# A change to a kernel

A Trainium2 kernel in Tile. Each change is traced through the code before it is run; then its result is given, and at the end why.

## The inputs

From the reference program:

~~~python
D_MODEL = 2048
BATCH = 1
SEQ = 256
DEPTH = 2
CONV_DIM = D_MODEL // 2
CONV_WIDTH = 31
NSA_HEADS = 16
NSA_HEAD_DIM = 64
NSA_KV_HEADS = 4
NSA_GROUP = NSA_HEADS // NSA_KV_HEADS
N_BRANCH = 3
CMP_LEN = 32
CMP_STRIDE = 16
CMP_HIDDEN = 2 * NSA_HEAD_DIM
SEL_LEN = 64
SEL_TOPK = 16
WINDOW = 512
Q_BLOCK = 128
FORCE_BONUS = 1e3
NEG_INF = -1e30
POOL_WINDOWS = (2, 4, 8, 16)
POOL_GROUPS = len(POOL_WINDOWS)
POOL_DIM = D_MODEL // POOL_GROUPS
D_FF = 4 * D_MODEL
EPS = 1e-6
Q_COLS = NSA_HEADS * NSA_HEAD_DIM
KV_COLS = NSA_KV_HEADS * NSA_HEAD_DIM
GATE_COLS = NSA_HEADS * N_BRANCH
IN_COLS = 2 * CONV_DIM + Q_COLS + 2 * N_BRANCH * KV_COLS + GATE_COLS
N_EVEN = (DEPTH + 1) // 2
N_ODD = DEPTH // 2
kernel_name = "hybrid_conv_nsa_pool_block"
_drawn_inputs = setup_inputs
def setup_inputs(seed: int = 0) -> dict:
    key = jax.random.key(seed)
    ks = jax.random.split(key, 24)
    nrm = lambda k, shape, s: jax.random.normal(k, shape, jnp.float32) * s
    dh = NSA_HEAD_DIM
    return {
        "x": nrm(ks[0], (BATCH, SEQ, D_MODEL), 1.0),
        "mix_norm": 1.0 + nrm(ks[1], (DEPTH, D_MODEL), 0.02),
        "mlp_norm": 1.0 + nrm(ks[2], (DEPTH, D_MODEL), 0.02),
        "w_mlp_in": nrm(ks[3], (DEPTH, D_MODEL, D_FF), D_MODEL ** -0.5),
        "w_mlp_out": nrm(ks[4], (DEPTH, D_FF, D_MODEL), D_FF ** -0.5),
        "w_in": nrm(ks[5], (N_EVEN, D_MODEL, IN_COLS), D_MODEL ** -0.5),
        "w_out": nrm(ks[6], (N_EVEN, D_MODEL, D_MODEL), D_MODEL ** -0.5),
        "conv_w": nrm(ks[7], (N_EVEN, CONV_WIDTH, CONV_DIM), CONV_WIDTH ** -0.5),
        "conv_b": nrm(ks[8], (N_EVEN, CONV_DIM), 0.01),
        "conv_ln_g": 1.0 + nrm(ks[9], (N_EVEN, CONV_DIM), 0.02),
        "conv_ln_b": nrm(ks[10], (N_EVEN, CONV_DIM), 0.01),
        "cmp_pos_k": nrm(ks[11], (N_EVEN, CMP_LEN, dh), 0.1),
        "cmp_pos_v": nrm(ks[12], (N_EVEN, CMP_LEN, dh), 0.1),
        "cmp_k_w1": nrm(ks[13], (N_EVEN, CMP_LEN * dh, CMP_HIDDEN), (CMP_LEN * dh) ** -0.5),
        "cmp_k_w2": nrm(ks[14], (N_EVEN, CMP_HIDDEN, dh), CMP_HIDDEN ** -0.5),
        "cmp_v_w1": nrm(ks[15], (N_EVEN, CMP_LEN * dh, CMP_HIDDEN), (CMP_LEN * dh) ** -0.5),
        "cmp_v_w2": nrm(ks[16], (N_EVEN, CMP_HIDDEN, dh), CMP_HIDDEN ** -0.5),
        "pool_w": nrm(ks[17], (N_ODD, POOL_GROUPS, POOL_DIM, POOL_DIM), POOL_DIM ** -0.5),
        "pool_scale": 1.0 + nrm(ks[18], (N_ODD, D_MODEL), 0.02),
        "final_norm": 1.0 + nrm(ks[19], (D_MODEL,), 0.02),
    }
def setup_inputs(seed=0):
    import zlib
    import numpy as np
    out = dict(_drawn_inputs(seed))
    spreads = {}
    factors = {'mix_norm': 3.814,
     'conv_b': 20.045,
     'conv_ln_g': 22.73,
     'conv_ln_b': 52.198,
     'cmp_pos_k': 8.0,
     'pool_scale': 17.466,
     'final_norm': 8.496,
     'mlp_norm': 7.187,
     'cmp_pos_v': 7.582}
    for name, (base, spread) in spreads.items():
        noise = np.random.default_rng([zlib.crc32(name.encode()), seed]).standard_normal(out[name].shape)
        drawn = base * np.exp(spread * noise) if base else spread * noise
        out[name] = __import__('jax').numpy.asarray(drawn.astype(out[name].dtype))
    for name, factor in factors.items():
        out[name] = (out[name] * factor).astype(out[name].dtype)
    return out
~~~

## The kernel

This version passes the check below. Parts that the changes do not touch are left out, as marked.

~~~python
from contextlib import ExitStack
import numpy as np
import concourse.bass as bass
import concourse.tile as tile
from concourse import mybir
from concourse._compat import with_exitstack
F32 = mybir.dt.float32
F32R = mybir.dt.float32r
AF = mybir.ActivationFunctionType
ALU = mybir.AluOpType
AX = mybir.AxisListType.X
PSUM = bass.MemoryType.PSUM
P = 128
S = 256
D = 2048
FF = 8192
KT = D // P
CONV = 1024
CW = 31
HEADS = 16
DH = 64
NCMP = 15
EPS = 1e-6
NEG = -1e30
AHEAD_DMA = 2
AHEAD_SPLIT = 2
RAW_BUFS = 3
PLAIN = 3
WARM = 4
RATE_GLU, RATE_KV, RATE_Q, RATE_O = 1.5, 1.3, 2.2, 1.5
W_BUFS = 3
O_ORDER = ((0, 0), (1, 0), (0, 1), (1, 1), (2, 0), (2, 1), (3, 0), (3, 1))
V_MIX0, V_MIX1, V_MLP0, V_MLP1, V_CB, V_LNG, V_LNB, V_PK, V_PV, V_PS, V_GF = 0, 16, 32, 48, 64, 72, 80, 88, 104, 120, 136
POOL_W = (2, 4, 8, 16)
class Weights:
    def __init__(self, tc, nc, pool, src, n):
        self.nc, self.pool, self.src, self.n = nc, pool, src, n
        self.raw, self.parts = {}, {}
        self.loaded = self.split = self.used = 0
        self.done, self.cut, self.lead, self.work = 0.0, 2, 0, self.pieces()
    def load(self, pieces=1):
        t = self.pool.tile([P, D], F32, tag="raw", bufs=RAW_BUFS, name="wraw")
        n = D // pieces
        for i in range(pieces):
            self.nc.sync.dma_start(t[:, i * n:(i + 1) * n], self.src[self.loaded, :, i * n:(i + 1) * n])
            yield
        self.raw[self.loaded] = t
        self.loaded += 1
    def load_to(self, k):
        while self.loaded <= min(k, self.n - 1):
            for _ in self.load():
                pass
    def pieces(self):
        nc = self.nc
        while self.split < self.n:
            if self.split >= PLAIN:
                raw = self.raw.pop(self.split)
                hi = self.pool.tile([P, D], F32R, tag="whi", bufs=W_BUFS, name="whi")
                lo = self.pool.tile([P, D], F32R, tag="wlo", bufs=W_BUFS, name="wlo")
# ... lines 60 to 73 left out
    def advance(self, k):
        while self.split < self.n and self.split + self.done < k:
            next(self.work)
    def quarter(self, q):
        self.advance(self.used + AHEAD_SPLIT - 1 + (q + 1) / 4)
    def next(self, k=4):
        u = self.used
        self.used += 1
        self.load_to(u + AHEAD_SPLIT + AHEAD_DMA)
        self.advance(u + AHEAD_SPLIT + self.lead)
        parts = (self.raw.pop(u),) if u < PLAIN else self.parts.pop(u)
        return [t.rearrange("p (k f) -> p k f", k=k) for t in parts]
@with_exitstack
def trunk(ctx: ExitStack, tc: tile.TileContext, a: dict, out: bass.AP, dump: dict | None = None):
# ... lines 88 to 90 left out
    const = ctx.enter_context(tc.tile_pool(name="const", bufs=1, side="left"))
    wpool = ctx.enter_context(tc.tile_pool(name="wpool", bufs=1, side="left"))
    act = ctx.enter_context(tc.tile_pool(name="act", bufs=1, side="left"))
    mm = nc.tensor.matmul
    W = Weights(tc, nc, wpool, a["ws"], a["ws"].shape[0])
    xraw = act.tile([P, KT, S], F32, tag="xr", bufs=1, name="xraw")
    vec = const.tile([P, a["vec"].shape[1]], F32, name="vec")
# ... lines 98 to 105 left out
    ident = const.tile([P, P], F32, name="ident")
    nc.scalar.dma_start(ident, a["ident"])
    identr = const.tile([P, P], F32R, name="identr")
    neg_half = const.tile([P, 2], F32, name="neg_half")
    nc.vector.memset(neg_half, -0.5)
    onesm = const.tile([P, P], F32, name="onesm")
    nc.vector.memset(onesm, 1.0 / CONV)
    def rms(ss, scale=1.0 / D):
        ms = const.tile([P, 2], F32, tag="ms", bufs=2, name="ms")
        nc.vector.tensor_scalar(ms, ss, scale, EPS, op0=ALU.mult, op1=ALU.add)
        r = const.tile([P, 2], F32, tag="r", bufs=2, name="r")
        nc.gpsimd.tensor_tensor(r, ms, neg_half, op=ALU.pow)
        return r
    def transpose(out, src):
        n = src.shape[0]
        nc.tensor.transpose(out, src, ident[0:n, 0:n])
    def split_evac(hi, lo, src):
        nc.scalar.activation(hi, src, AF.Copy)
        nc.vector.tensor_sub(lo, src, hi.bitcast(F32))
    xT = [None] * 4
    x = None
    def split_x_tile(dt, g0):
        if dt % 4 == 0:
            xT[dt // 4] = act.tile([P, 4, 512], F32R, tag="xT", bufs=4, name="xT")
        t, g = xT[dt // 4][:, dt % 4], vec[:, g0 + dt:g0 + dt + 1]
        nc.scalar.activation(t[:, 0:256], x[:, dt], AF.Copy, scale=g)
        nc.vector.scalar_tensor_tensor(t[:, 256:512], x[:, dt], g, t[:, 0:256].bitcast(F32),
                                       op0=ALU.mult, op1=ALU.subtract)
    with ExitStack() as mx:
        mix = mx.enter_context(tc.tile_pool(name="mix", bufs=1, side="right", reuse_waits="tile"))
        ps1 = mx.enter_context(ExitStack())
        ps = ps1.enter_context(tc.tile_pool(name="ps1", bufs=1, space=PSUM, reuse_waits="tile"))
        def acc1(n=256, dt=F32):
            return ps.tile([P, 512], dt, tag="acc", bufs=8, name="acc")[:, 0:n]
        zeros = mix.tile([P, 512], F32, tag="p", bufs=3, name="zeros")
# ... lines 141 to 143 left out
        def token_sum(src, out):
            for tok in range(2):
                mm(out[:, tok:tok + 1], src[:, tok * P:(tok + 1) * P], onesm[:, 0:1], start=(tok == 0), stop=True,
                   skip_group_check=True)
        def to_rows(src, t, out):
            for tok in range(2):
                transpose(t[:, tok * P:(tok + 1) * P], src[:, tok:tok + 1].to_broadcast([P, P]))
            nc.scalar.activation(out, t, AF.Copy)
        x32 = [mix.tile([P, 8, S], F32, tag="q8", bufs=2, name="x32") for _ in range(2)]
        sqt = mix.tile([P, 2, 4, S], F32, tag="e8", bufs=1, name="sq", padded_shape=[P, 2, 5, S])
# ... lines 154 to 165 left out
        r0 = const.tile([P, 2], F32, name="r0")
        rbc = mix.tile([P, S], F32, name="rbc")
        pss = acc1(2)
        def start_steps():
            yield lambda: token_sum(sq[0][:, 0], pss)
            yield lambda: nc.vector.tensor_copy(r0, rms(pss, CONV / D))
            yield lambda: None
            yield lambda: to_rows(r0, acc1(), rbc)
        for j in range(4):
            xT[j] = act.tile([P, 4, 512], F32R, tag="xT", bufs=4, name="xT")
            split_evac(xT[j][:, :, 0:256], xT[j][:, :, 256:512], x32[j // 2][:, 4 * (j % 2):4 * (j % 2) + 4])
        cw = const.tile([P, 8, CW], F32, name="cw")
# ... lines 178 to 181 left out
        def pump(n):
            nonlocal conv, credit
            credit = min(credit + n, 1000 if n > 100 else 24)
            while conv is not None and credit >= 1:
                what = next(conv, "end")
                if what == "end":
                    conv = None
                elif what == "wait":
                    return
                credit -= 1
        def beside(q):
            W.quarter(q)
            pump(rate)
            if steps:
                steps.pop(0)()
        def unit_cols(acc):
            w = W.next(16)
            for u in range(4):
                X = xT[u]
                for k in range(4):
                    kk_ = 4 * u + k
                    st, sp = kk_ == 0, kk_ == 15
                    if len(w) == 1:
                        mm(acc, w[0][:, kk_], x32[kk_ // 8][:, kk_ % 8], start=st, stop=sp)
                    else:
                        hi, lo = w
                        mm(acc, hi[:, kk_], X[:, k, 0:256], start=st, stop=False)
                        mm(acc, hi[:, kk_], X[:, k, 256:512], start=False, stop=False)
                        mm(acc, lo[:, kk_], X[:, k, 0:256], start=False, stop=sp)
                beside(u)
        def mm3_toks(acc, X, k, hi, lo, tok, first, last):
            xh, xl = X[:, k, tok * P:(tok + 1) * P], X[:, k, 256 + tok * P:256 + (tok + 1) * P]
            mm(acc, xh, hi, start=first, stop=False)
            mm(acc, xh, lo, start=False, stop=False)
            mm(acc, xl, hi, start=False, stop=last)
        ctile = act.tile([P, 8 * 286 + 8 * 256], F32, tag="xr", bufs=1, name="ctile")
# ... lines 218 to 221 left out
        csum = mix.tile([P, S], F32, name="csum")
# ... lines 223 to 243 left out
        def glu(ct, acc):
            sg = mix.tile([P, 256], F32, tag="row", bufs=4, name="sg")
            nc.vector.tensor_mul(sg, acc, rbc)
            nc.scalar.activation(sg, sg, AF.Sigmoid)
            nc.vector.tensor_mul(sg, sg, rbc)
            return sg
# ... lines 250 to 261 left out
        for i in range(2):
            t = mix.tile([P, KT, P], F32, tag="q8", bufs=2, name="w1")
            nc.gpsimd.dma_start(t, a["cmp_w1"][i])
            w1.append(t)
        w2 = const.tile([P, 2, P], F32, name="w2")
        nc.gpsimd.dma_start(w2, a["cmp_w2"])
        wgl = []
        for i in range(2):
            t = mix.tile([P, 512], F32, tag="tt", bufs=3, name="wgl")[:, 0:384]
            nc.gpsimd.dma_start(t, a["wgl"][:, i * 384:(i + 1) * 384])
            wgl.append(t.rearrange("p (k f) -> p k f", k=8))
        kk = mix.tile([P, 2, 5, 256], F32, tag="e8", bufs=1, name="kk")
        nc.gpsimd.memset(kk[:, :, 4], 0.0)
        for pr, v0 in enumerate((V_PK, V_PV)):
            nc.scalar.activation(kk[:, pr, 4, 0:32:2], vec[:, v0:v0 + 16], AF.Copy)
        def normed(acc, name):
            t = mix.tile([P, 256], F32, tag="row", bufs=4, name=name)
            nc.vector.tensor_mul(t, acc, rbc)
            return t
        for pr in range(2):
            for i in range(2):
# ... lines 283 to 285 left out
                for s in range(2):
                    src = t[64 * s:64 * s + 64]
                    nc.scalar.activation(kk[0:64, pr, 2 * i + s], src, AF.Copy)
                    nc.scalar.activation(kk[64:128, pr, 2 * i + s, 0:255], src[:, 1:256], AF.Copy)
        kk2 = mix.tile([P, 2, 2, 2, 256], F32R, name="kk2")
        klo = mix.tile([P, 2, 2, 256], F32R, name="klo")
        v = mix.tile([P, 2, 2, 256], F32, name="v")
        def keys_values(br):
            for i in range(2):
# ... lines 295 to 297 left out
                hi = mix.tile([P, 256], F32R, tag="row", bufs=4, name="khi")
                split_evac(hi, klo[:, i, br], t)
                for h in range(2):
                    for o in range(2):
                        nc.scalar.activation(kk2[64 * o:64 * o + 64, i, h, br], t[64 * h:64 * h + 64], AF.Copy)
            accs = [acc1() for _ in range(2)]
            for u in range(2):
                hi, lo = W.next(8)
                for tok in range(2):
                    for k in range(8):
                        mm3_toks(accs[tok], xT[2 * u + k // 4], k % 4, hi[:, k], lo[:, k], tok,
                                 u == 0 and k == 0, u == 1 and k == 7)
                        if k % 4 == 3:
                            beside(2 * tok + k // 4)
            for tok in range(2):
                nc.scalar.activation(v[:, br, tok], accs[tok], AF.Copy, scale=r0[:, tok:tok + 1])
        hid = mix.tile([P, 2, 4, 16], F32, name="hid")
        wg = [None]
        def hidden_steps(i):
            pc = []
            def product(k0):
                if k0 == 0:
                    pc.append(acc1(75))
                for k in range(k0, k0 + 4):
                    mm(pc[0], w1[i][:, k], kk[:, i, :, 2 * k:2 * k + 225:16], start=(k == 0), stop=(k == KT - 1))
            def silu():
                pb = const.tile([P, 1], F32, tag="pb", bufs=2, name="pb")
                nc.vector.tensor_copy(pb, pc[0][:, 60:61])
                hz = const.tile([P, 4, 15], F32, tag="hz", bufs=2, name="hz")
                nc.vector.tensor_scalar(hz.rearrange("p g n -> p (g n)"), pc[0][:, 0:60], pb, None, op0=ALU.add)
                hs = const.tile([P, 4, 15], F32, tag="hs", bufs=2, name="hs")
                nc.scalar.activation(hs, hz, AF.Sigmoid)
                nc.gpsimd.memset(hid[:, i, :, 15:16], 0.0)
                nc.vector.tensor_mul(hid[:, i, :, 0:15], hz, hs)
            return [lambda k0=k0: product(k0) for k0 in range(0, KT, 4)] + [silu]
        def split_gates():
            w = mix.tile([P, KT, P], F32R, tag="q8", bufs=2, name="wg")
            wg[0] = w
            for i in range(2):
                k = slice(8 * i, 8 * i + 8)
                nc.scalar.activation(w[:, k, 48:64], wgl[i][:, :, 0:16], AF.Copy, scale=0.0)
                split_evac(w[:, k, 0:48], w[:, k, 64:112], wgl[i])
        kcT = mix.tile([P, 2, 2, 2, 16], F32R, name="kcT")
        vb = mix.tile([P, 4, 4, 64], F32, name="vb")
        def cmp_keys():
            pc = acc1(64)
            mm(pc, w2[:, 0], hid[:, 0].rearrange("p g n -> p (g n)"), start=True, stop=True)
            kc = pc.rearrange("p (m h n) -> p m h n", m=2, h=2)
            nc.scalar.activation(kcT[:, :, :, 0], kc, AF.Copy)
            nc.scalar.activation(kcT[:, :, :, 1], kc, AF.Copy, scale=0.0)
            for half in range(2):
                b = slice(64 * half, 64 * half + 64)
                nc.vector.tensor_sub(kcT[b, :, half, 1], kc[b, :, half], kcT[b, :, half, 0].bitcast(F32))
        hv = mix.tile([P, 4, 4, 32], F32, tag="p", bufs=3, name="hv")
        nc.gpsimd.memset(hv, 0.0)
        nc.gpsimd.memset(vb, 0.0)
        def cmp_vals():
            for r in range(4):
                nc.scalar.activation(hv[:, :, r, 0:16], hid[:, 1], AF.Copy)
        def cmp_vals2():
            pc = acc1()
            for g in range(4):
                mm(pc[:, g * 64:(g + 1) * 64], hv[:, g].rearrange("p r n -> p (r n)"), w2[:, 1, 0:64],
                   start=True, stop=True)
            for r in range(4):
                nc.scalar.activation(vb[32 * r:32 * r + 32, :, r], pc[32 * r:32 * r + 32].rearrange(
                    "p (g d) -> p g d", g=4), AF.Copy)
        nop = lambda: None
        steps += [nop, nop] + hidden_steps(0) + hidden_steps(1) + [split_gates, cmp_keys,
                                                                   cmp_vals, nop, nop, cmp_vals2]
        keys_values(0)
        keys_values(1)
        assert not steps
        gates = mix.tile([P, 2, HEADS, 3], F32, name="gates")
# ... lines 372 to 376 left out
        gT = mix.tile([P, 256], F32, tag="row", bufs=4, name="gT")
        nc.scalar.activation(gT[0:112], pg, AF.Copy)
        pgt = [None]
        def gates_1():
            pgt = bank("T")[:, 0:224].rearrange("p (t c) -> p t c", t=2)
            for tok in range(2):
                transpose(pgt[:, tok], gT[0:112, tok * P:(tok + 1) * P])
            g = gates.rearrange("p t h b -> p t (h b)")
            nc.scalar.activation(g, pgt[:, :, 64:112], AF.Copy)
            nc.vector.tensor_add(g, g, pgt[:, :, 0:48])
            for tok in range(2):
                nc.scalar.activation(g[:, tok], g[:, tok], AF.Sigmoid, scale=r0[:, tok:tok + 1])
        masks = const.tile([P, P + 33], F32, name="masks")
        nc.gpsimd.dma_start(masks, a["masks"])
        cmaskr = const.tile([P, P], F32R, name="cmaskr")
        nc.scalar.activation(cmaskr, masks[:, 0:P], AF.Copy)
        valid = masks[:, P + 32:P + 33]
        madd = masks[:, P:P + 32].rearrange("p (t n) -> p t n", t=2)
        ps1.close()
        ps2 = mx.enter_context(ExitStack())
        ps = ps2.enter_context(tc.tile_pool(name="ps2", bufs=1, space=PSUM, reuse_waits="tile"))
        o_tok = mix.tile([P, 2, 1024], F32, tag="e8", bufs=1, name="o_tok")
        qT, Pt, Tt, SM, PV, PC, PP = {}, {}, {}, {}, {}, {}, {}
        def bank(tag, dt=F32):
            return ps.tile([P, 512], dt, tag=tag, bufs=2, name=tag)
        def of_step(s):
            return s // 4, s // 2 % 2, 1 - s % 2
        def scores(s):
            j, half, tok = of_step(s)
            n = P * (tok + 1)
            b = slice(64 * half, 64 * half + 64)
            S_ = bank("S")[:, 0:2 * n].rearrange("p (b k) -> p b k", b=2)
            q = qT[j][:, half, tok * P:(tok + 1) * P]
            mm(S_, q, kk2[:, j // 4, half, :, 0:n], start=True, stop=False)
            mm(S_, q[b], klo[b, j // 4, :, 0:n], start=False, stop=False)
            mm(S_[:, :, n - P:n], identr, cmaskr[:, None].to_broadcast([P, 2, P]), start=False, stop=True)
            if s % 4 == 0:
                SM[j] = const.tile([P, 2, 2, 2], F32, tag="sums", bufs=4, name="sums")
            nb = const.tile([P, 2], F32, tag="nb", bufs=3, name="nb")
            p = mix.tile([P, 2, n], F32, tag="p", bufs=3, name="p", padded_shape=[P, 2, 256])
            nc.vector.tensor_reduce(nb, S_, axis=AX, op=ALU.max, negate=True)
            nc.vector.tensor_scalar(nb, nb, r0[:, tok:tok + 1], None, op0=ALU.mult)
            for br in range(2):
                nc.scalar.activation(p[:, br], S_[:, br], AF.Exp, scale=r0[:, tok:tok + 1], bias=nb[:, br:br + 1],
                                     accum_out=SM[j][:, tok, half, br:br + 1])
            Pt[s] = p
        def transpose_p(s):
            tok = of_step(s)[2]
            n = 2 * (tok + 1)
            p = Pt.pop(s).rearrange("p b (k q) -> p (b k) q", q=P)
            tt = mix.tile([P, n, P], F32, tag="tt", bufs=3, name="tt", padded_shape=[P, 4, P])
            Tt[s] = tt
            t = bank("T")
            for i in range(n):
                transpose(t[:, i * P:(i + 1) * P], p[:, i])
            nc.scalar.activation(tt.rearrange("p b q -> p (b q)"), t[:, 0:n * P], AF.Copy)
        def values(s):
            j, half, tok = of_step(s)
            g = 2 * (j // 4) + half
            if s % 4 == 0:
                PV[j] = bank("PV").rearrange("p (t h b d) -> p t h b d", t=2, h=2, b=2)
            tt = Tt.pop(s)
            nk = tok + 1
            for br in range(2):
                for kb in range(nk):
                    mm(PV[j][:, tok, half, br], tt[:, br * nk + kb], v[:, br, kb, g * 64:(g + 1) * 64],
                       start=(s % 4 == 0 and br == 0 and kb == 0), stop=(kb == nk - 1), skip_group_check=True)
        def o_view(m, r):
            return o_tok[:, :, m * 512:(m + 1) * 512].rearrange("p t (h r d) -> p t h r d", h=2, r=4)[:, :, :, r]
        def combine(j):
            m, r = divmod(j, 4)
            w = const.tile([P, 2, 2, 2], F32, tag="w", bufs=2, name="w")
            nc.vector.reciprocal(w, SM.pop(j))
            nc.vector.tensor_mul(w, w, gates[:, :, 8 * m + r:8 * m + r + 5:4, 1:3])
            tmp = mix.tile([P, 2, 2, 2, 64], F32, tag="ln", bufs=3, name="cmb")
            nc.vector.tensor_tensor(tmp.rearrange("p t h b d -> p (t h b) d"),
                                    PV.pop(j).rearrange("p t h b d -> p (t h b) d"),
                                    w.rearrange("p t h b -> p (t h b)")[:, :, None].to_broadcast([P, 8, 64]),
                                    op=ALU.mult)
            nc.vector.tensor_add(o_view(m, r), tmp[:, :, :, 0], tmp[:, :, :, 1])
        def step(s):
            def run():
                if 0 <= s - 2 < 32:
                    transpose_p(s - 2)
                if s < 32:
                    scores(s)
                if 0 <= s - 3 < 32:
                    values(s - 3)
                if s >= 7 and s % 4 == 3:
                    combine((s - 7) // 4)
            return run
        def cmp_scores(j):
            m, r = divmod(j, 4)
            sc = bank("T")[:, 0:128].rearrange("p (t h i n) -> p t h i n", t=2, h=2, i=2)
            for tok in range(2):
                for half in range(2):
                    mm(sc[:, tok, half], qT[j][:, half, tok * P:(tok + 1) * P], kcT[:, m, half],
                       start=(tok == 0 and half == 0), stop=True, skip_group_check=True)
            if r == 0:
                PC[m] = mix.tile([P, 2, 2, 4, 16], F32, tag="scm", bufs=1, name="scm")
            lo = const.tile([P, 2, 2, 16], F32, tag="sclo", bufs=2, name="sclo")
            nc.scalar.activation(lo, sc[:, :, :, 1], AF.Copy)
            pc = PC[m][:, :, :, r]
            nc.vector.tensor_add(pc, sc[:, :, :, 0], lo)
            for tok in range(2):
                nc.vector.scalar_tensor_tensor(pc[:, tok], pc[:, tok], r0[:, tok:tok + 1],
                                               madd[:, tok, None].to_broadcast([P, 2, 16]),
                                               op0=ALU.mult, op1=ALU.add)
        def cmp_exp(m):
            PP[m] = mix.tile([P, 2, 2, 4, 32], F32, tag="pp", bufs=1, name="pp")
            nc.gpsimd.memset(PP[m], 0.0)
            cm = const.tile([P, 16], F32, tag="cm", bufs=2, name="cm")
            s3 = PC[m].rearrange("p t h r n -> p (t h r) n")
            nc.vector.tensor_reduce(cm, s3, axis=AX, op=ALU.max)
            nc.vector.tensor_tensor(s3, s3, cm[:, :, None].to_broadcast([P, 16, 16]), op=ALU.subtract)
            nc.scalar.activation(s3, s3, AF.Exp)
        def cmp_weigh(m):
            s3 = PC[m].rearrange("p t h r n -> p (t h r) n")
            sm = const.tile([P, 2, 2, 4], F32, tag="csm", bufs=2, name="csm")
            sm3 = sm.rearrange("p t h r -> p (t h r)")
            nc.vector.tensor_reduce(sm3, s3, axis=AX, op=ALU.add)
            nc.vector.reciprocal(sm3, sm3)
            for half in range(2):
                g = 2 * m + half
                nc.vector.tensor_mul(sm[:, :, half], sm[:, :, half], gates[:, :, 4 * g:4 * g + 4, 0])
            nc.vector.tensor_scalar(sm[:, 0], sm[:, 0], valid, None, op0=ALU.mult)
            pp = PP[m]
            nc.vector.tensor_tensor(pp.rearrange("p t h r n -> p (t h r) n")[:, :, 0:16], s3,
                                    sm3[:, :, None].to_broadcast([P, 16, 16]), op=ALU.mult)
            PC[m] = pp
        def cmp_transpose(m):
            t = bank("T")
            for tok in range(2):
                for half in range(2):
                    i = 2 * tok + half
                    transpose(t[:, i * P:(i + 1) * P], PC[m][:, tok, half].rearrange("p r n -> p (r n)"))
            pcT = mix.tile([P, 2, 2, P], F32, tag="ln", bufs=3, name="pcT")
            nc.scalar.activation(pcT.rearrange("p t g q -> p (t g q)"), t, AF.Copy)
            PC[m] = pcT
        def cmp_values(m):
            for half in range(2):
                g = 2 * m + half
                pv = bank("T")
                for tok in range(2):
                    mm(pv[:, tok * 256:(tok + 1) * 256], PC[m][:, tok, half], vb[:, g].rearrange("p r d -> p (r d)"),
                       start=(tok == 0), stop=True, skip_group_check=True)
                o = o_tok[:, :, g * 256:(g + 1) * 256]
                nc.vector.tensor_add(o, o, pv.rearrange("p (t d) -> p t d", t=2))
        yc = [None, None]
        ln = {}
        def ln_mean():
            pm = bank("T")[:, 0:256]
            mm(pm, onesm, csum, start=True, stop=True)
            ln["mean"] = mix.tile([P, 256], F32, tag="row", bufs=4, name="mean")
            nc.scalar.activation(ln["mean"], pm, AF.Copy)
        def ln_center(i):
            c = cacc[:, 2 * i:2 * i + 2]
            nc.vector.tensor_tensor(c, c, ln["mean"][:, None].to_broadcast([P, 2, 256]), op=ALU.subtract)
            ln[i] = mix.tile([P, 2, 256], F32, tag="ln", bufs=3, name="sq")
            nc.scalar.activation(ln[i], c, AF.Square)
        def ln_squares(i):
            sq = ln.pop(i)
            if i == 0:
                nc.vector.tensor_add(csum, sq[:, 0], sq[:, 1])
            else:
                for k in range(2):
                    nc.vector.tensor_add(csum, csum, sq[:, k])
        def ln_var():
            pv = bank("T")[:, 0:2]
            token_sum(csum, pv)
            ln["rstd"] = rms(pv, 1.0)
        def ln_rows():
            out = mix.tile([P, 256], F32, tag="row", bufs=4, name="rstd")
            to_rows(ln["rstd"], bank("T")[:, 0:256], out)
            ln["rstd"] = out
        def ln_scale(i):
            for ct in (2 * i, 2 * i + 1):
                nc.vector.scalar_tensor_tensor(cacc[:, ct], cacc[:, ct], vec[:, V_LNG + ct:V_LNG + ct + 1],
                                               ln["rstd"], op0=ALU.mult, op1=ALU.mult)
        def ln_swish(i):
            if i % 2 == 0:
                yc[i // 2] = mix.tile([P, 4, 512], F32R, tag="q8", bufs=2, name="yc")
            y = yc[i // 2]
            sg = mix.tile([P, 2, 256], F32, tag="ln", bufs=3, name="lsg")
            for k in range(2):
                ct = 2 * i + k
                nc.scalar.activation(sg[:, k], cacc[:, ct], AF.Sigmoid, bias=vec[:, V_LNB + ct:V_LNB + ct + 1])
                nc.vector.scalar_tensor_tensor(cacc[:, ct], cacc[:, ct], vec[:, V_LNB + ct:V_LNB + ct + 1],
                                               sg[:, k], op0=ALU.add, op1=ALU.mult)
            c = slice(2 * (i % 2), 2 * (i % 2) + 2)
            split_evac(y[:, c, 0:256], y[:, c, 256:512], cacc[:, 2 * i:2 * i + 2])
        both = lambda *fns: lambda: [f() for f in fns]
        one = lambda f, *a_: lambda: f(*a_)
        ln_steps = [ln_mean, nop] + [both(one(ln_center, i), one(ln_center, i + 1)) for i in (0, 2)]
        ln_steps += [both(one(ln_squares, i), one(ln_squares, i + 1)) for i in (0, 2)] + [ln_var, nop, ln_rows]
        ln_steps += [both(one(ln_scale, i), one(ln_swish, i)) for i in range(4)]
        yo = []
        def o_transposed(m, b):
            if not yo:
                yo.extend(act.tile([P, 4, 512], F32R, tag="xT", bufs=4, name="yo") for _ in range(2))
            tp = bank("T")
            for d2 in range(2):
                dt = 4 * m + 2 * b + d2
                for tok in range(2):
                    transpose(tp[:, d2 * 256 + tok * P:d2 * 256 + (tok + 1) * P], o_tok[:, tok, dt * P:(dt + 1) * P])
            split_evac(yo[m][:, 2 * b:2 * b + 2, 0:256], yo[m][:, 2 * b:2 * b + 2, 256:512],
                       tp.rearrange("p (d t) -> p d t", d=2))
        rate = RATE_Q
        steps += [gates_1]
        for j in range(8):
            if j == 7:
                steps[2] = both(steps[2], one(o_transposed, 0, 0))
                steps[3] = both(steps[3], one(o_transposed, 0, 1))
            qT[j] = mix.tile([P, 2, 256], F32R, tag="q", bufs=2, name="q")
            acc = bank("acc")[:, 0:256]
            unit_cols(acc)
            for h in range(2):
                b = slice(64 * h, 64 * h + 64)
                nc.scalar.activation(qT[j][b, h], acc[b], AF.Copy, scale=DH ** -0.5)
            for h in range(2):
                b, o = slice(64 * h, 64 * h + 64), slice(64 - 64 * h, 128 - 64 * h)
                nc.vector.scalar_tensor_tensor(qT[j][o, h], acc[b], DH ** -0.5, qT[j][b, h].bitcast(F32),
                                               op0=ALU.mult, op1=ALU.subtract)
            new = [step(4 * j + i) for i in range(4)]
            new[1] = both(new[1], one(cmp_scores, j))
            if j == 7:
                new += [step(s) for s in range(32, 36)]
            m = j // 4
            if j % 4 == 3:
                new[1] = both(new[1], one(cmp_exp, m))
                new[2] = both(new[2], one(cmp_weigh, m))
            if j == 4 or j == 7:
                new[-3] = both(new[-3], one(cmp_transpose, (j - 1) // 4))
                new[-1] = both(new[-1], one(cmp_values, (j - 1) // 4))
            if j == 0:
                new.insert(0, nop)
            steps += new
        rate = RATE_O
        xt = [None] * 4
        def load_x(i, n, tag, bufs):
            t = (act if tag == "xT" else mix).tile([P, n, S], F32, tag=tag, bufs=bufs, name="xt",
                                                   padded_shape=[P, 8, S])
            nc.sync.dma_start(t, a["xT"][:, 4 * i:4 * i + n])
            for q in range(n // 4):
                xt[i + q] = t[:, 4 * q:4 * q + 4]
        load_x(0, 8, "xT", 4)
        load_x(2, 4, "xT", 4)
        def o_half():
            if steps:
                steps.pop(0)()
            elif ln_steps and conv is None:
                ln_steps.pop(0)()
            pump(rate)
        accs = {}
        for dc, u in O_ORDER:
            if (dc, u) == (1, 0):
                while len(steps) > 4:
                    steps.pop(0)()
            if u == 0:
                accs[dc] = [bank("S" if dc == 1 else "acc").rearrange("p (f t) -> p f t", f=2) for _ in range(2)]
            if u == 1 and dc == 0:
                while steps:
                    steps.pop(0)()
                o_transposed(1, 0)
                o_transposed(1, 1)
                load_x(3, 4, "e8", 1)
            hi, lo = W.next()
            for k in range(4):
                X = yo[u][:, k]
                for ft in range(4):
                    acc = accs[dc][ft // 2][:, ft % 2]
                    f = slice(ft * P, (ft + 1) * P)
                    mm(acc, hi[:, k, f], X[:, 0:256], start=(u == 0 and k == 0 and ft % 2 == 0), stop=False,
                       skip_group_check=True)
                    mm(acc, hi[:, k, f], X[:, 256:512], start=False, stop=False, skip_group_check=True)
                    mm(acc, lo[:, k, f], X[:, 0:256], start=False, stop=(u == 1 and k == 3), skip_group_check=True)
                W.quarter(k)
                o_half()
            if u == 1:
                for i in range(2):
                    d = xt[dc][:, 2 * i:2 * i + 2]
                    nc.vector.tensor_add(d, d, accs[dc][i])
            if dc == 1 and u == 1:
                pump(1000)
                conv = None
        while ln_steps:
            ln_steps.pop(0)()
        if "cacc" in dump:
            nc.sync.dma_start(dump["cacc"], cacc)
# ... lines 666 to 668 left out
        ps = ctx.enter_context(tc.tile_pool(name="ps3", bufs=1, space=PSUM, reuse_waits="tile"))
        def bank3():
            return ps.tile([P, 512], F32, tag="acc", bufs=8, name="acc")
        x = act.tile([P, KT, S], F32, tag="xr", bufs=1, name="x")
        for i in range(8):
            hi, lo = W.next(8)
            acc = bank3().rearrange("p (f t) -> p f t", f=2)
            for k in range(8):
                X = yc[k // 4][:, k % 4]
                for ft in range(2):
                    f = slice(ft * P, (ft + 1) * P)
                    mm(acc[:, ft], hi[:, k, f], X[:, 0:256], start=(k == 0 and ft == 0), stop=False,
                       skip_group_check=True)
                    mm(acc[:, ft], hi[:, k, f], X[:, 256:512], start=False, stop=False, skip_group_check=True)
                    mm(acc[:, ft], lo[:, k, f], X[:, 0:256], start=False, stop=(k == 7), skip_group_check=True)
                if k % 2:
                    W.quarter(k // 2)
            nc.vector.tensor_add(x[:, 2 * i:2 * i + 2], xt[i // 2][:, 2 * (i % 2):2 * (i % 2) + 2], acc)
            for dt in (2 * i, 2 * i + 1):
                split_x_tile(dt, V_MLP0)
        if "x1" in dump:
            nc.sync.dma_start(dump["x1"], x)
    W.lead = 1
    mlp = ctx.enter_context(tc.tile_pool(name="mlp", bufs=1, side="right", reuse_waits="tile"))
    def add_squares(dt, ssq):
        if dt == 0:
            nc.scalar.activation(ssq, x[:, dt], AF.Square)
        else:
            j = mlp.tile([P, 256], F32, tag="sq", bufs=2, name="sq")
            nc.scalar.activation(j, x[:, dt], AF.Square)
            nc.vector.tensor_add(ssq, ssq, j)
    def ssq_tile():
        return mlp.tile([P, 256], F32, tag="ssq", bufs=2, name="ssq")
    def unit_wide(acc, X):
        hi, lo = W.next(16)
        for k in range(16):
            Xk = X[k // 4][:, k % 4]
            if k < 15:
                mm(acc, hi[:, k], Xk, start=(k == 0), stop=False)
            mm(acc[:, 0:256], lo[:, k], Xk[:, 0:256], start=False, stop=False)
        mm(acc, hi[:, 15], Xk, start=False, stop=True)
    def both_halves(acc):
        b = mlp.tile([P, 256], F32, tag="b", bufs=3, name="b")
        nc.scalar.activation(b, acc[:, 256:512], AF.Copy)
        t = mlp.tile([P, 256], F32, tag="t", bufs=3, name="t")
        nc.vector.tensor_add(t, acc[:, 0:256], b)
        return t
    def run_mlp(after):
        ssq = ssq_tile()
        r2 = mlp.tile([P, 256], F32, tag="r2", bufs=2, name="r2")
        for c in range(4):
            hT = []
            for ft in range(16):
                if ft % 4 == 0:
                    hT.append(mlp.tile([P, 4, 512], F32R, tag="h", bufs=5, name="h"))
                acc = bank3()
                unit_wide(acc, xT)
                t = both_halves(acc)
                nc.vector.scalar_tensor_tensor(t, t, 0.0, t, op0=ALU.max, op1=ALU.mult)
                h = hT[-1][:, ft % 4]
                split_evac(h[:, 0:256], h[:, 256:512], t)
                if c == 0 and 2 <= ft < 10:
                    add_squares(2 * ft - 4, ssq)
                    add_squares(2 * ft - 3, ssq)
                if c == 0 and ft == 12:
                    pr = bank3()[:, 0:256]
                    mm(pr, onesm, ssq, start=True, stop=True)
                    nc.vector.tensor_scalar(r2, pr, CONV / D, EPS, op0=ALU.mult, op1=ALU.add)
                    nc.vector.reciprocal(r2, r2)
            for dt in range(16):
# ... lines 739 to 745 left out
    def factor(ssq):
        pss = bank3()[:, 0:2]
        for tok in range(2):
            mm(pss[:, tok:tok + 1], ssq[:, tok * P:(tok + 1) * P], onesm[:, 0:1], start=(tok == 0), stop=True,
               skip_group_check=True)
        return rms(pss, CONV / D)
    pm = mlp.tile([P, 2, 4, 256], F32R, name="pm")
    for i in range(2):
        pmf = mlp.tile([P, 4, 256], F32, tag="z", bufs=4, name="pmf")
        nc.scalar.dma_start(pmf.rearrange("p g t -> p (g t)"), a["pm"][:, i * 1024:(i + 1) * 1024])
        nc.scalar.activation(pm[:, i], pmf, AF.Copy)
    first_cols = mlp.tile([P, 4, 15], F32, name="first_cols")
    nc.scalar.dma_start(first_cols.rearrange("p g t -> p (g t)"), a["first_cols"].to_broadcast([P, 60]))
    psw = mlp.tile([P, KT], F32, name="psw")
    for gi in range(4):
        nc.vector.tensor_scalar(psw[:, 4 * gi:4 * gi + 4], vec[:, V_PS + 4 * gi:V_PS + 4 * gi + 4],
                                1.0 / POOL_W[gi], None, op0=ALU.mult)
    ssq1 = ssq_tile()
    def after0(dt):
        split_x_tile(dt, V_MIX1)
        add_squares(dt, ssq1)
# ... lines 767 to 770 left out
    def pool_project(gi):
        hi, lo = W.next()
        acc = [bank3() for _ in range(2)]
        X = xT[gi]
# ... lines 775 to 782 left out
        z = [mlp.tile([P, 2, 512], F32R, tag="z", bufs=4, name="z") for _ in range(2)]
        for tok in range(2):
            r = r1[0][:, tok:tok + 1]
            nc.scalar.activation(z[tok][:, 0], acc[tok], AF.Copy, scale=r)
            nc.vector.scalar_tensor_tensor(z[tok][:, 1], acc[tok], r, z[tok][:, 0].bitcast(F32),
                                           op0=ALU.mult, op1=ALU.subtract)
        return z
    def pool_mean(gi, z):
        acc = [bank3().rearrange("p (f t) -> p f t", f=2) for _ in range(2)]
        for ft in range(4):
            o, f = acc[ft // 2][:, ft % 2], slice(ft * P, (ft + 1) * P)
            for i in range(2):
                mm(o, z[0][:, i, f], pm[:, 0, gi], start=(ft % 2 == 0 and i == 0), stop=False, skip_group_check=True)
                mm(o[:, P:256], z[1][:, i, f], pm[:, 1, gi, P:256], start=False, stop=(i == 1), skip_group_check=True)
        for i in range(2):
            o = acc[i][:, :, 0:15]
            nc.vector.tensor_tensor(o, o, first_cols[:, gi, None].to_broadcast([P, 2, 15]), op=ALU.mult)
        for ft in range(4):
            dt = 4 * gi + ft
            nc.vector.scalar_tensor_tensor(x[:, dt], acc[ft // 2][:, ft % 2], psw[:, dt:dt + 1], x[:, dt],
                                           op0=ALU.mult, op1=ALU.add)
            split_x_tile(dt, V_MLP1)
    z = {0: pool_project(0)}
    for gi in range(4):
        if gi < 3:
            z[gi + 1] = pool_project(gi + 1)
        pool_mean(gi, z.pop(gi))
    if "x3" in dump:
        nc.sync.dma_start(dump["x3"], x)
    ssq2 = ssq_tile()
    def last(dt):
        add_squares(dt, ssq2)
        nc.scalar.activation(x[:, dt], x[:, dt], AF.Copy, scale=vec[:, V_GF + dt:V_GF + dt + 1])
    run_mlp(last)
    r = factor(ssq2)
    row = bank3()[:, 0:256]
    for tok in range(2):
        transpose(row[:, tok * P:(tok + 1) * P], r[:, tok:tok + 1].to_broadcast([P, P]))
    rs = mlp.tile([P, 256], F32, tag="t", bufs=3, name="rs")
# ... lines 822 to 826 left out
def _units(w, k, f):
    K, F = w.shape
    u = w.reshape(K // (k * P), k, P, F // f, f).transpose(3, 0, 2, 1, 4)
    return u.reshape(-1, P, k * f)
# ... lines 831 to 843 left out
    def mlp(l):
        for c in range(4):
            fs = slice(c * 2048, (c + 1) * 2048)
            yield _units(n["w_mlp_in"][l][:, fs], 16, P)
            yield _units(n["w_mlp_out"][l][fs], 16, P)
# ... lines 849 to 859 left out
    madd = np.where(ok, 0.0, NEG).reshape(2, P, 16).transpose(1, 0, 2).reshape(P, 32)
# ... lines 861 to 878 left out
def kernel(**inputs):
    import concourse.bacc as bacc
    from concourse.bass_utils import run_bass_kernel_spmd
    arrays = _layout(inputs)
    nc = bacc.Bacc("TRN2", target_bir_lowering=False, num_devices=1)
    aps = {k: nc.dram_tensor(f"in_{k}", v.shape, mybir.dt.from_np(v.dtype), kind="ExternalInput").ap()
           for k, v in arrays.items()}
    out = nc.dram_tensor("out", (P, KT, S), F32, kind="ExternalOutput").ap()
    with tile.TileContext(nc) as tc:
        trunk(tc, aps, out)
    r = run_bass_kernel_spmd(nc, [{f"in_{k}": v for k, v in arrays.items()}], core_ids=[0])
    return r.results[0]["out"].transpose(2, 1, 0).reshape(1, S, D)
~~~

## The check

Each version is built for the chip and then run in the instruction-level simulator with its race detector on. The run must end, and the outputs must be finite and agree with the reference within bounds. A version can fail by a data race, a semaphore race, a deadlock, NaN or inf, wrong values, a read of memory that it has not written, or a refusal by the build. The simulator fills memory that was never written with NaN and refuses most reads of bytes that still belong to an earlier tile. Tile gives a tile its slot at its first write; tiles of one tag take their slots in the order in which the code first writes them, while other ready work may be reordered; a deadlock over slots is found when the kernel is built.

## Change 1, to the kernel above

~~~diff
--- before.py
+++ after.py
@@ -396,7 +396,7 @@
         ps2 = mx.enter_context(ExitStack())
         ps = ps2.enter_context(tc.tile_pool(name="ps2", bufs=1, space=PSUM, reuse_waits="tile"))
         o_tok = mix.tile([P, 2, 1024], F32, tag="e8", bufs=1, name="o_tok")
-        qT, Pt, Tt, SM, PV, PC, PP = {}, {}, {}, {}, {}, {}, {}
+        qT, Pt, Tt, SM, PV, PC, PP, ab = {}, {}, {}, {}, {}, {}, {}, {}
         def bank(tag, dt=F32):
             return ps.tile([P, 512], dt, tag=tag, bufs=2, name=tag)
         def of_step(s):
@@ -415,21 +415,27 @@
             nb = const.tile([P, 2], F32, tag="nb", bufs=3, name="nb")
             p = mix.tile([P, 2, n], F32, tag="p", bufs=3, name="p", padded_shape=[P, 2, 256])
             nc.vector.tensor_reduce(nb, S_, axis=AX, op=ALU.max, negate=True)
-            nc.vector.tensor_scalar(nb, nb, r0[:, tok:tok + 1], None, op0=ALU.mult)
-            for br in range(2):
-                nc.scalar.activation(p[:, br], S_[:, br], AF.Exp, scale=r0[:, tok:tok + 1], bias=nb[:, br:br + 1],
-                                     accum_out=SM[j][:, tok, half, br:br + 1])
-            Pt[s] = p
+            def exps():
+                for br in range(2):
+                    nc.scalar.activation(p[:, br], S_[:, br], AF.Exp, bias=nb[:, br:br + 1],
+                                         accum_out=SM[j][:, tok, half, br:br + 1])
+                return p
+            Pt[s] = exps
         def transpose_p(s):
-            tok = of_step(s)[2]
-            n = 2 * (tok + 1)
+            n = 2 * (of_step(s)[2] + 1)
             p = Pt.pop(s).rearrange("p b (k q) -> p (b k) q", q=P)
-            tt = mix.tile([P, n, P], F32, tag="tt", bufs=3, name="tt", padded_shape=[P, 4, P])
-            Tt[s] = tt
             t = bank("T")
             for i in range(n):
                 transpose(t[:, i * P:(i + 1) * P], p[:, i])
-            nc.scalar.activation(tt.rearrange("p b q -> p (b q)"), t[:, 0:n * P], AF.Copy)
+            def evac():
+                tt = mix.tile([P, n, P], F32, tag="tt", bufs=3, name="tt", padded_shape=[P, 4, P])
+                nc.scalar.activation(tt.rearrange("p b q -> p (b q)"), t[:, 0:n * P], AF.Copy)
+                return tt
+            Tt[s] = evac
+        def transposed():
+            for s in Tt:
+                if callable(Tt[s]):
+                    Tt[s] = Tt[s]()
         def values(s):
             j, half, tok = of_step(s)
             g = 2 * (j // 4) + half
@@ -456,18 +462,22 @@
             nc.vector.tensor_add(o_view(m, r), tmp[:, :, :, 0], tmp[:, :, :, 1])
         def step(s):
             def run():
+                transposed()
+                if 0 <= s - 1 < 32:
+                    Pt[s - 1] = Pt[s - 1]()
                 if 0 <= s - 2 < 32:
                     transpose_p(s - 2)
                 if s < 32:
                     scores(s)
-                if 0 <= s - 3 < 32:
-                    values(s - 3)
-                if s >= 7 and s % 4 == 3:
-                    combine((s - 7) // 4)
+                if 0 <= s - 4 < 32:
+                    values(s - 4)
+                if s >= 8 and s % 4 == 0:
+                    combine((s - 8) // 4)
             return run
         def cmp_scores(j):
             m, r = divmod(j, 4)
-            sc = bank("T")[:, 0:128].rearrange("p (t h i n) -> p t h i n", t=2, h=2, i=2)
+            transposed()
+            sc = (ab.pop(j)[:, 256:384] if j < 7 else bank("T")[:, 0:128]).rearrange("p (t h i n) -> p t h i n", t=2, h=2, i=2)
             for tok in range(2):
                 for half in range(2):
                     mm(sc[:, tok, half], qT[j][:, half, tok * P:(tok + 1) * P], kcT[:, m, half],
@@ -478,10 +488,7 @@
             nc.scalar.activation(lo, sc[:, :, :, 1], AF.Copy)
             pc = PC[m][:, :, :, r]
             nc.vector.tensor_add(pc, sc[:, :, :, 0], lo)
-            for tok in range(2):
-                nc.vector.scalar_tensor_tensor(pc[:, tok], pc[:, tok], r0[:, tok:tok + 1],
-                                               madd[:, tok, None].to_broadcast([P, 2, 16]),
-                                               op0=ALU.mult, op1=ALU.add)
+            nc.vector.tensor_add(pc, pc, madd[:, :, None].to_broadcast([P, 2, 2, 16]))
         def cmp_exp(m):
             PP[m] = mix.tile([P, 2, 2, 4, 32], F32, tag="pp", bufs=1, name="pp")
             nc.gpsimd.memset(PP[m], 0.0)
@@ -505,6 +512,7 @@
                                     sm3[:, :, None].to_broadcast([P, 16, 16]), op=ALU.mult)
             PC[m] = pp
         def cmp_transpose(m):
+            transposed()
             t = bank("T")
             for tok in range(2):
                 for half in range(2):
@@ -514,6 +522,7 @@
             nc.scalar.activation(pcT.rearrange("p t g q -> p (t g q)"), t, AF.Copy)
             PC[m] = pcT
         def cmp_values(m):
+            transposed()
             for half in range(2):
                 g = 2 * m + half
                 pv = bank("T")
@@ -567,13 +576,15 @@
             split_evac(y[:, c, 0:256], y[:, c, 256:512], cacc[:, 2 * i:2 * i + 2])
         both = lambda *fns: lambda: [f() for f in fns]
         one = lambda f, *a_: lambda: f(*a_)
-        ln_steps = [ln_mean, nop] + [both(one(ln_center, i), one(ln_center, i + 1)) for i in (0, 2)]
-        ln_steps += [both(one(ln_squares, i), one(ln_squares, i + 1)) for i in (0, 2)] + [ln_var, nop, ln_rows]
+        ln_steps = [ln_mean, nop, both(one(ln_center, 0), one(ln_center, 1))]
+        ln_steps += [both(one(ln_squares, i), one(ln_center, i + 2)) for i in range(2)]
+        ln_steps += [both(one(ln_squares, 2), one(ln_squares, 3)), ln_var, nop, ln_rows]
         ln_steps += [both(one(ln_scale, i), one(ln_swish, i)) for i in range(4)]
         yo = []
         def o_transposed(m, b):
             if not yo:
                 yo.extend(act.tile([P, 4, 512], F32R, tag="xT", bufs=4, name="yo") for _ in range(2))
+            transposed()
             tp = bank("T")
             for d2 in range(2):
                 dt = 4 * m + 2 * b + d2
@@ -582,25 +593,28 @@
             split_evac(yo[m][:, 2 * b:2 * b + 2, 0:256], yo[m][:, 2 * b:2 * b + 2, 256:512],
                        tp.rearrange("p (d t) -> p d t", d=2))
         rate = RATE_Q
+        W.cut = 4
         steps += [gates_1]
         for j in range(8):
             if j == 7:
                 steps[2] = both(steps[2], one(o_transposed, 0, 0))
                 steps[3] = both(steps[3], one(o_transposed, 0, 1))
             qT[j] = mix.tile([P, 2, 256], F32R, tag="q", bufs=2, name="q")
-            acc = bank("acc")[:, 0:256]
+            ab[j] = bank("acc")
+            acc = ab[j][:, 0:256]
             unit_cols(acc)
+            qf = mix.tile([P, 256], F32, tag="row", bufs=4, name="qf")
+            nc.vector.scalar_tensor_tensor(qf, acc, DH ** -0.5, rbc, op0=ALU.mult, op1=ALU.mult)
             for h in range(2):
                 b = slice(64 * h, 64 * h + 64)
-                nc.scalar.activation(qT[j][b, h], acc[b], AF.Copy, scale=DH ** -0.5)
+                nc.scalar.activation(qT[j][b, h], qf[b], AF.Copy)
             for h in range(2):
                 b, o = slice(64 * h, 64 * h + 64), slice(64 - 64 * h, 128 - 64 * h)
-                nc.vector.scalar_tensor_tensor(qT[j][o, h], acc[b], DH ** -0.5, qT[j][b, h].bitcast(F32),
-                                               op0=ALU.mult, op1=ALU.subtract)
+                nc.vector.tensor_sub(qT[j][o, h], qf[b], qT[j][b, h].bitcast(F32))
             new = [step(4 * j + i) for i in range(4)]
             new[1] = both(new[1], one(cmp_scores, j))
             if j == 7:
-                new += [step(s) for s in range(32, 36)]
+                new += [step(s) for s in range(32, 37)]
             m = j // 4
             if j % 4 == 3:
                 new[1] = both(new[1], one(cmp_exp, m))
@@ -688,7 +702,7 @@
                 split_x_tile(dt, V_MLP0)
         if "x1" in dump:
             nc.sync.dma_start(dump["x1"], x)
-    W.lead = 1
+    W.lead, W.cut = 1, 2
     mlp = ctx.enter_context(tc.tile_pool(name="mlp", bufs=1, side="right", reuse_waits="tile"))
     def add_squares(dt, ssq):
         if dt == 0:
~~~

### Trace

1. The hunks in the diff's order.
- Hunk 1 adds the dict `ab`.
- Hunk 2 defers the Exp of `scores(s)` into a closure `exps`, dropping its r0 scale and the r0 multiply of `nb`. It also defers the PSUM copy of `transpose_p` into `evac`, which now makes the "tt" tile. `transposed()` runs pending closures.
- Hunk 3 makes `step(s)` call `transposed()`, then the Exp of s-1, then `transpose_p(s - 2)`, `scores(s)`, `values(s - 4)`, and `combine((s - 8) // 4)` at s % 4 == 0. `cmp_scores` takes columns 256:384 of the "acc" bank when j < 7.
- Hunk 4 replaces the r0 scale-and-mask with one add of `madd`.
- Hunks 5, 6 and 8 insert `transposed()` before uses of bank "T".
- Hunk 7 reorders `ln_steps`.
- Hunk 9 sets `W.cut = 4`, makes `qf` (tag "row") carry DH**-0.5 times `rbc`, and lengthens the tail to `range(32, 37)`.
- Hunk 10 sets `W.cut` back to 2.

2. Hunk 2, scale. Is r0 still applied to the scores? `qf = acc * DH**-0.5 * rbc` on [P, 256]. The free axis is tokens, and `rbc` holds the per-token factor on every partition, since `to_rows(r0, acc1(), rbc)` writes it. Scores are therefore already normalised in q. The added mask loses its r0 factor, but it stays a hugely negative or zero number. `nb` is the negated maximum of the same scaled scores. The algebra closes.

3. Hunk 2, the S banks. "S" has bufs=2. `scores(s)` fills one bank, and `exps` of s reads it in step s+1, ahead of `scores(s+1)`. At most one unread bank precedes a new one. `p` is first written in `exps`, in order s = 0, 1, 2, and transposed one step later. `nb` (bufs=3) is written in step s and read in step s+1. The closure variables are locals of each call, so there is no late binding. Closed.

4. Hunk 2, the T banks. Can a pending `evac` be overtaken by two new "T" tiles, so that the second waits on a read issued later? The printed users while steps run are `transpose_p` (after `transposed()` at the top of the step), `cmp_scores(7)`, `cmp_transpose`, `cmp_values` and `o_transposed`, each of which calls `transposed()` first. `gates_1` runs before any `transpose_p`. The ln functions run only when `steps` is empty, after step 36; `transpose_p(31)` is in step 33 and its copy in step 34. `Tt[s] = Tt[s]()` keeps the key set, so iterating is legal. Closed.

5. Hunk 3, values and PV. `transpose_p(s-2)` at step s gives `Tt[s-2]`, it is a tile by step s+1 at the latest, and `values` of that index comes at step s+2. Trips: transpose 0 at step 2, copy at 3, values 0 at 4; transpose 31 at step 33, copy at 34, values 31 at 35. `PV[j]` opens at step 4j+4 while `PV[j-1]` awaits its `combine` at that same step, and `PV[j-2]` was combined at step 4j. Two slots suffice. `SM[j]` gets its last sums in step 4j+4, before `combine(j)` at step 4j+8. Closed.

6. Hunk 3, the "acc" bank. After j=0 the queue is nop, step 0, step 1 with `cmp_scores(0)`, step 2, step 3. Four are popped in unit 1, and one is left over for each later j. `cmp_scores(j)` thus runs inside unit j+1, while `ab[j+1]` holds the other slot. `ab[j+2]` is first written later. The first matmul of the group has start=True. By the Trainium skill's page on PSUM this clears bits of the whole bank and no data, and the later matmuls overwrite their disjoint columns. `qf` read columns 0:256 earlier. Closed.

7. Hunk 3, who needs `combine` at its old time? Formerly `s >= 7 and s % 4 == 3` gave `combine(3)` at step 19, since (19-7)//4 = 3. Now (s-8)//4 = 3 needs s = 20. The consumer is `cmp_values`, with `o = o_tok[:, :, g * 256:(g + 1) * 256]` and `nc.vector.tensor_add(o, o, pv...)`. It reads o_tok before adding to it.

8. When does `cmp_values(0)` run? The lines are `if j == 4 or j == 7:` and `new[-1] = both(new[-1], one(cmp_values, (j - 1) // 4))`. At j = 4, `new = [step(16), step(17), step(18), step(19)]`; nothing is appended, because only j == 7 appends. So `new[-1]` is step 19, and `cmp_values(0)` follows directly. Step 19 now does `values(15)` and no combine. `combine(3)` is in step 20, the first step queued at j = 5, hence later in program order.

9. Which bytes are affected? `combine(3)` has m=0, r=3 and writes `o_view(0, 3)`: columns 192:256 and 448:512 for both tokens. `cmp_values(0)` with g=0 reads 0:256, and with g=1 reads 256:512. Combines 0, 1 and 2 ran at steps 8, 12 and 16, so r=0..2 are written. Is there another writer of r=3? The only printed writers of `o_tok` are `combine` and `cmp_values`; it has no memset. The slot is tag "e8", bufs=1, previously `sq` and `kk`. `kk` spans 2·5·256 = 2560 floats per partition and o_tok 2·1024 = 2048, so the unread-for columns still hold bytes of `kk`. The vector add therefore reads bytes o_tok never wrote. No schedule repairs it: the read precedes the write in program order, and Tile keeps that order as a WAR dependency.

10. Consequence beyond the read: `combine(3)` then assigns `o_view(0, 3)` afresh, dropping the compressed branch of two heads. That would give wrong values if the read were tolerated. For m=1 the tail was lengthened: `new[-1]` at j=7 is step 36, `combine(7)` runs in it, then `cmp_values(1)`. That side is in order, so the fault is confined to m=0.

11. Remaining hunks. `madd[:, :, None]` broadcast to [P, 2, 2, 16] matches `pc`. `tensor_sub(qT[j][o, h], qf[b], qT[j][b, h])` has both inputs at the same start partition, within the Vector rule of the Trainium skill's page on VectorE. `ln_steps` holds fewer "ln" tiles at once than bufs=3 allows, and `ln_squares(0)` overwrites `csum` after `ln_mean` used it. At (1, 0) of O_ORDER ten queued steps have shrunk to six and the loop pops to four, so the Exp of 31 in step 32 has run before the "S" banks are retaken. `pieces` is partly left out, so the effect of `W.cut = 4` is not judged.

12. Weighing. The reads of S, T, PV and acc close. The certain fault is `cmp_values(0)` reading o_tok's r=3 columns one step before `combine(3)` writes them. It is met before any wrong output could be compared. The forecast is a refused read of memory the tile never wrote.

Verdict before the run: it reads memory that it has not written, or goes out of bounds (chance of passing: 3 in 100).

### Result

The version read memory that it had not written, or went out of bounds.

~~~text
RuntimeError: Attempt to read data for sbuf tensor o_tok_2065 (id: 157) accessed memory that's potentially conflicting with
  - sq_107 (line 153, id: 18)
  - kk_1122 (line 273, id: 90)
~~~

## Trying a fix

Steps 7 to 9 found it: the message's o_tok_2065 is read by `cmp_values(0)` over bytes shared with sq_107 and kk_1122, tag "e8". The repair must queue that call after `combine(3)`, in step 20; this keeps the later `combine`.

~~~diff
--- before.py
+++ after.py
@@ -622,5 +622,8 @@
             if j == 4 or j == 7:
                 new[-3] = both(new[-3], one(cmp_transpose, (j - 1) // 4))
-                new[-1] = both(new[-1], one(cmp_values, (j - 1) // 4))
+            if j == 5:
+                new[0] = both(new[0], one(cmp_values, 0))
+            if j == 7:
+                new[-1] = both(new[-1], one(cmp_values, 1))
             if j == 0:
                 new.insert(0, nop)
~~~

`combine(3)` now writes both r=3 slices before `cmp_values(0)` adds to them, and `o_transposed(0, 0)` comes only in step 25. The copy of transpose 18 is run before the two new "T" tiles, and "tt" then holds 17 and 18. `pcT` lives one step longer among three "ln" slots, which left-out convolution code might share. The unseen effect of `W.cut = 4` is the larger remaining risk, so a pass is likely but not certain. Chance of passing: 82 in 100.

The patched version passed the check.

The run confirms the patch as a whole: with the compressed add queued behind step 20 the version passes, with `W.cut = 4` in place; it was not run on a chip. It cures the fault and keeps the later `combine`. Only the place of `cmp_values(0)` among the steps is given up. Whether left-out code shares the "ln" slots was a guess, and the run shows only that no fault followed. For m=1 the order already held, so no other printed place needs mending.

## Why change 1 failed

For most reads, the vector add's here among them, a tile's bytes must be written before an instruction reads them, and while they belong to an earlier tile of the slot such a read is refused. That rule comes from the check and the message. Before the change, step 19 itself ran `combine(3)` ahead of `cmp_values(0)`.

By the code a chip would be harmed too (not run): `combine(3)` writes `o_view(0, 3)` afterwards without accumulating, so two heads lose their compressed branch.

The trace in hindsight. Steps 7 to 9 decided it. Their numbers recount: combines 0 to 3 at steps 8, 12, 16 and 20, `cmp_values(0)` after step 19, columns 192:256 and 448:512, 2560 floats for `kk`.

Step 1 is false: "Hunk 10 sets `W.cut` back to 2". The diff has nine hunks. `W.cut = 4` is in hunk 8 with `qf`, the reset is hunk 9, and the `transposed()` of `o_transposed` is in hunk 7 with `ln_steps`. This does not touch the finding.

Step 2's "hugely negative or zero" rests, for `cmaskr`, on mask contents built in left-out lines; for `madd` the line `np.where(ok, 0.0, NEG)` is printed. Step 11 leaves `W.cut` to the left-out `pieces`; the patched version passes with that line kept.

To carry over. When a pipeline change moves a write of part of a tile to a later trip, recompute the trip of every consumer of those bytes, including one queued by list position such as `new[-1]`, and especially one that reads and adds in place.
